# A change to a kernel

A Trainium2 kernel in raw Bass. Each change is traced through the code before it is run; then its result is given, and at the end why.

## The inputs

From the reference program:

~~~python
D_MODEL = 1024
BATCH = 1
SEQ = 256
DEPTH = 1
DEC_BATCH = 8
DEC_SEQ = 8
PAST_LEN = 2048
PAGE_SIZE = 128
MIX_WIDTH = D_MODEL
POOL_WIDTH = MIX_WIDTH // 2
POOL_WINDOWS = (2, 4, 8, 16)
POOL_GROUPS = len(POOL_WINDOWS)
POOL_GROUP_DIM = POOL_WIDTH // POOL_GROUPS
POOL_MAX = max(POOL_WINDOWS)
DN_WIDTH = MIX_WIDTH - POOL_WIDTH
DN_HEAD_DIM = 128
DN_HEADS = DN_WIDTH // DN_HEAD_DIM
CONV_W = 4
DN_CHUNK = 64
IN_WIDTH = POOL_WIDTH + 4 * DN_WIDTH + 2 * DN_HEADS
N_EXPERTS = 32
TOP_K = 4
D_FF = D_MODEL
SWIGLU_LIMIT = 7.0
SWIGLU_ALPHA = 1.702
MOE_BLOCK = 128
PLE_DIM = 256
NORM_EPS = 1e-6
kernel_name = "hybrid_pool_gdn_moe_ple_step"
~~~

The reference program's inputs, by name, type and shape:

~~~text
x_prompt: float32 [1, 256, 1024]
x_sample: float32 [8, 8, 1024]
state_pool: float32 [1, 8, 15, 512]
state_conv: float32 [1, 8, 3, 1536]
state_ssm: float32 [1, 8, 4, 128, 128]
p_prompt: float32 [1, 1, 256, 256]
p_sample: float32 [1, 8, 8, 256]
ln_mix: float32 [1, 1024]
w_in: float32 [1, 1024, 2568]
pool_w: float32 [1, 4, 128, 128]
pool_scale: float32 [1, 512]
conv_w: float32 [1, 4, 1536]
a_log: float32 [1, 4]
dt_bias: float32 [1, 4]
dn_norm: float32 [1, 128]
w_out: float32 [1, 1024, 1024]
ln_moe: float32 [1, 1024]
router_w: float32 [1, 1024, 32]
router_b: float32 [1, 32]
w_gate: float32 [1, 32, 1024, 1024]
b_gate: float32 [1, 32, 1024]
w_up: float32 [1, 32, 1024, 1024]
b_up: float32 [1, 32, 1024]
w_down: float32 [1, 32, 1024, 1024]
b_down: float32 [1, 32, 1024]
ln_ple: float32 [1, 1024]
w_ple_gate: float32 [1, 1024, 1024]
w_ple: float32 [1, 256, 1024]
final_norm: float32 [1024]
~~~

## The kernel

This version passes the check below. Parts that the changes do not touch are left out, as marked.

~~~python
from contextlib import ExitStack
import concourse.bass as bass
from concourse import mybir
F32 = mybir.dt.float32
I32 = mybir.dt.int32
BF16 = mybir.dt.bfloat16
ALU = mybir.AluOpType
ACT = mybir.ActivationFunctionType
AX_X = mybir.AxisListType.X
P = 128
D_MODEL = 1024
KT = D_MODEL // P
SEQ = 256
DB, DS = 8, 8
NSAMP = DB * DS
# ... lines 16 to 21 left out
PH = max(WINDOWS) - 1
HEADS = 4
CONV = 4
CH = CONV - 1
QKV_T = 3 * HEADS
IN_W = POOL_W + 4 * HEADS * P + 2 * HEADS
NB_IN = 5
E = 32
# ... lines 30 to 35 left out
CAP = 64
PAIRS = E // 2
TURNS = PAIRS // 2
MID = TURNS // 2
EPAD = E + 2
RING = 8
SLOT = 4096
CPM = 4
RPP = 4
CPP = 3 * CPM
NCH = PAIRS * CPP
TURN = 2 * CPP
# ... lines 48 to 51 left out
WIDE = 96
# ... lines 53 to 55 left out
IN_ORDER = [2, 1, 3, 0, 4]
# ... lines 57 to 63 left out
def aux_use(pair_half, k, first):
    return 13 * pair_half + k - (6 if first else 0)
def chain(eng, own):
    counts = {}
    def step(ins, s=None, value=None):
        s = own if s is None else s
        counts[s.name] = counts.get(s.name, 0) + 1
        ins.then_inc(s, 1)
        eng.wait_ge(s, counts[s.name] if value is None else value)
    return step
def trunk_kernel(nc, d, o):
    with ExitStack() as ctx:
        def sb(name, shape, dt=F32):
            return ctx.enter_context(nc.sbuf_tensor(name, shape, dt))
        def sem(name):
            return ctx.enter_context(nc.semaphore(name))
        ring = sb("ring", [P, RING, SLOT])
        X = sb("x_resid", [P, NT * D_MODEL])
        H = sb("h_region", [P, QKV_T * T])
        HT = sb("ht_region", [P, KT * T])
        Q = sb("q_region", [P, QKV_T * QEW])
# ... lines 85 to 96 left out
        wrout = sb("wrout", [P, KT, E])
# ... lines 98 to 111 left out
        epsb = sb("epsb", [P, 2])
# ... lines 113 to 122 left out
        hT = HT[:, :].rearrange("p (k t) -> p k t", k=KT)
# ... lines 124 to 127 left out
        wtail = Z[:, 1736:1992].rearrange("p (k c) -> p k c", k=KT)
# ... lines 129 to 151 left out
        oss = sm(150, 4)
# ... lines 153 to 156 left out
        poolw = ring[:, 5, 0:512].rearrange("p (g d) -> p g d", g=PG)
        clast = ring[:, 5, 512:512 + QKV_T * DB * CH].rearrange("p (c r) -> p c r", c=QKV_T)
        ulast = ring[:, 5, 800:800 + PG * NSAMP].rearrange("p (c r) -> p c r", c=PG)
# ... lines 160 to 170 left out
        scratch = [quads(X[:, :], P), quads(ring[:, 0, :], P), quads(hmid[:, :].bitcast(F32), NSAMP)]
# ... lines 172 to 178 left out
        oN = [scratch[0][5], scratch[1][5],
              ring[0:NSAMP, 0, 3072:3584].rearrange("p (h d) -> p h d", h=HEADS)]
        qS2 = ring[0:NSAMP, 0, 3584:4096].rearrange("p (h d) -> p h d", h=HEADS)
        s0 = ring[:, 7, :].rearrange("p (b h e) -> p b h e", b=DB, h=HEADS)
        tilepart = [(causal, ones, 0, P), (causal, ones, P, P), (segcausal, seg, SEQ, NSAMP)]
        st_conv = ring[0:DB * CH, 7, 0:QKV_T * P]
        st_pool = ring[0:DB * PH, 7, 1536:2048]
        vrows = ring[0:77, 7, 2048:2176]
        lnrows = ring[0:KT // RPP, 7, 2176:2176 + RPP * P]
        outrow = ring[:, 6, :]
        order = wrout[:, 0:2, :].rearrange("p k e -> p (k e)").bitcast(I32)[:, 0:EPAD]
        xg = HT[:, 0:1024]
        xgT = HT[:, 1024:2048].rearrange("p (k s) -> p k s", k=KT)
        ind = HT[0:3 * E, 2048:2176].bitcast(BF16).rearrange("p (b s) -> p b s", b=2)
        gbuf, ubuf, sbuf_, hidf = (Q[:, i * 1024:(i + 1) * 1024] for i in range(4))
        hidT = hidf.rearrange("p (k s) -> p k s", k=KT)
# ... lines 195 to 206 left out
        bias_w = ring[:, 6, 0:768].rearrange("p (m f) -> p m f", m=3)
        bias_p = [ring[:, 6, 768 + i * 384:1152 + i * 384].bitcast(BF16).rearrange("p (m f) -> p m f", m=3) for i in range(3)]
# ... lines 209 to 228 left out
        first = Q[:, 3512:3544]
        ordf = Q[:, 3544:3544 + EPAD]
        wple = ring[:, 0, 0:2048].rearrange("p (k f) -> p k f", k=2)
        pin = ring[:, 1, 0:768].rearrange("p (t f) -> p t f", t=NT)
        pT = ring[:, 1, 1024:1024 + 2 * T].rearrange("p (k t) -> p k t", k=2)
        wpg = ring[:, 2:4, :].rearrange("p s (k f) -> p (s k) f", k=4)
        ppb = ring[:, 4, 0:3072].rearrange("p (t f) -> p t f", t=NT)
        sg3 = Q[:, 0:3072].rearrange("p (t f) -> p t f", t=NT)
        fnb = ring[:, 1, 2048:3072]
        vecs_in = sem("vecs_in")
        lnmix_in = sem("lnmix_in")
        x_in = [sem(f"x_in{t}") for t in range(NT)]
        win_in = [sem(f"win_in{b}") for b in range(NB_IN)]
        wtail_in = sem("wtail_in")
        smalls_in = sem("smalls_in")
        hist_in = sem("hist_in")
        wout_in = sem("wout_in")
        s0_in = sem("s0_in")
        xagain_in = [sem(f"xagain_in{t}") for t in range(NT)]
        bias_in = sem("bias_in")
        bias_split = sem("bias_split")
        bias_ready = sem("bias_ready")
        wrout_in = sem("wrout_in")
        h3_zero = sem("h3_zero")
        h_gathered = sem("h_gathered")
        hi_cast = sem("hi_cast")
        mid_cast = sem("mid_cast")
        rest = sem("rest")
        low = sem("low")
        s0_scaled = sem("s0_scaled")
        chunk_in = [sem(f"chunk_in{c}") for c in range(TURN)]
        ovch_in = [sem(f"ovch_in{c}") for c in range(OV_CHUNKS)]
        wpg_in = sem("wpg_in")
# ... lines 262 to 267 stand in the diff
        ov_used = sem("ov_used")
        ov_filled = [sem(f"ov_filled{b}") for b in range(2)]
        ov_drained = [sem(f"ov_drained{b}") for b in range(2)]
        win_used = sem("win_used")
        filled = [sem(f"filled{b}") for b in range(8)]
        drained = [sem(f"drained{b}") for b in range(8)]
        consts = sem("consts")
        h_ready = sem("h_ready")
        ext_zero = sem("ext_zero")
        acc_ready = sem("acc_ready")
        ct_ready = sem("ct_ready")
        sq_ready = sem("sq_ready")
        sq_used = sem("sq_used")
        kq_rows = sem("kq_rows")
        kq_packed = sem("kq_packed")
        d_ready = sem("d_ready")
        v_step = sem("v_step")
        a_step = sem("a_step")
        g_step = sem("g_step")
        v_mark = sem("v_mark")
        a_mark = sem("a_mark")
        VM = {n: i + 1 for i, n in enumerate(
            ["bat", "ba", "sp_in", "g", "gcs", "nkq", "tok"] + [f"diff{t}" for t in range(NT)] + [f"U{t}" for t in range(NT)]
            + ["kd", "kS2", "os0", "rs0", "os2", "rs2", "os1", "rs1", "x20", "S2", "x22", "S0", "r0", "r2", "sel0", "m80", "x21a", "sse", "sel2", "m82",
               "x21b", "ssel02", "r1", "sel1", "m81", "ssel1", "sgat", "table"]
            + [f"moe{t}" for t in range(NT)] + [f"h3{t}" for t in range(NT)]
# ... lines 294 to 333 left out
        for n in (["vecA"] + [f"hT{t}{hf}" for t in range(NT) for hf in range(2)]
                  + ["pr8", "vec", "sc", "sp", "pr9", "ba", "pr10", "pr11", "bar", "pr4", "pr5", "pr6", "pr7",
                     "pr12", "nkq", "pr13", "pr14", "pr15", "gcs", "egs", "pr0", "tok", "pr1", "pr2", "pr3"]
                  + [f"{m}{t}" for t in range(NT) for m in ("G", "kk", "qk")]
# ... lines 338 to 384 left out
        chunk_src = {"g": d["w_gate"][0], "u": d["w_up"][0], "d": d["w_down"][0]}
        def load_chunk(eng, c, pair_experts, s):
            cc = c % CPP
            r = cc % CPM // 2 * RPP * P
            w = chunk_src["gud"[cc // CPM]][bass.ds(pair_experts[cc % 2], 1)]
            eng.dma_start(slot(c), w[:, r:r + RPP * P, :].rearrange("a (p k) f -> p (a k) f", p=P)).then_inc(s, 16)
        def slot(c):
            return ring[:, c % RING, :].rearrange("p (k f) -> p k f", k=RPP)
        def load_half(eng, c, pair_experts, part, s):
            cc = c % CPP
            r = cc % CPM // 2 * RPP * P
            w = chunk_src["gud"[cc // CPM]][bass.ds(pair_experts[cc % 2], 1)]
            rows = w[:, r:r + RPP * P, :].rearrange("a (p k) f -> p (a k) f", p=P)
            eng.dma_start(slot(c)[:, 2 * part:2 * part + 2], rows[:, 2 * part:2 * part + 2]).then_inc(s, 16)
        def ov_chunk(e, c):
            w = chunk_src["gud"[c // 2]][bass.ds(e, 1)]
            r = (c % 2) * 4 * P
            return w[:, r:r + 4 * P, :].rearrange("a (p k) f -> p (a k) f", p=P)
        def aux_base(b, first):
            return base[b] if first else base[b] - 3
        block = ctx.enter_context(nc.Block())
        @block.sync
        def _(sp):
            for t, (t0, n) in enumerate(TILES):
                src = d["x_prompt"][0, t0:t0 + n] if t < 2 else d["x_sample"].rearrange("b s d -> (b s) d")
                sp.dma_start(x3[0:n, t, :], src).then_inc(x_in[t], 16)
            def load_win(i):
                b = IN_ORDER[i]
# ... lines 413 to 419 stand in the diff
                sp.dma_start(vrows[r:r + k, :], d[n][0].rearrange("(k p) -> k p", p=P)).then_inc(vecs_in, 16)
                r += k
            sp.dma_start(vrows[r:r + CONV * QKV_T, :],
                         d["conv_w"][0].rearrange("j (c p) -> (j c) p", p=P)).then_inc(vecs_in, 16)
            sp.dma_start(lnrows, d["ln_moe"][0].rearrange("(c w) -> c w", w=RPP * P)).then_inc(vecs_in, 16)
            sp.dma_start(st_conv, d["state_conv"][0].rearrange("b r c -> (b r) c")).then_inc(hist_in, 16)
            sp.dma_start(st_pool, d["state_pool"][0].rearrange("b r c -> (b r) c")).then_inc(hist_in, 16)
            for m, n in enumerate(("b_gate", "b_up", "b_down")):
                sp.dma_start(bias_w[:, m, :], d[n][0].rearrange("e (q f) -> (e q) f", q=4)).then_inc(bias_in, 16)
            sp.wait_ge(small_zero, 1)
            sp.dma_start(wtail[:, :, 0:8], d["w_in"][0, :, NB_IN * 512:IN_W].rearrange("(k p) c -> p k c", p=P)
                         ).then_inc(wtail_in, 16)
            sp.dma_start(alog, d["a_log"][0:1, :].broadcast_to([P, HEADS])).then_inc(smalls_in, 16)
            sp.dma_start(dtb, d["dt_bias"][0:1, :].broadcast_to([P, HEADS])).then_inc(smalls_in, 16)
            sp.dma_start(brow[:, :], d["router_b"][0:1, :].broadcast_to([P, E])).then_inc(smalls_in, 16)
            for i in range(1, NB_IN):
                load_win(i)
            sp.wait_ge(bias_split, 1)
            for i in range(3):
                for q in range(4):
                    sp.dma_start(bias3[i * E:(i + 1) * E, :].rearrange("e (m q f) -> e m q f", m=3, q=4)[:, :, q],
                                 bias_p[i][q::4]).then_inc(bias_ready, 16)
            sp.dma_start(wrout[:, :, :], d["router_w"][0].rearrange("(k p) e -> p k e", p=P)).then_inc(wrout_in, 16)
            sp.dma_start(poolw, d["pool_w"][0].rearrange("g c e -> c g e")).then_inc(poolw_in, 16)
            is_drained(sp, "vecA"), is_drained(sp, "vec"), is_drained(sp, "sc"), is_drained(sp, "sp")
            sp.dma_start(s0, d["state_ssm"][0].rearrange("b h d e -> d b h e")).then_inc(s0_in, 16)
            for c in range(1, 5):
                sp.wait_ge(win_used, c + 1)
                load_chunk(sp, c, (0, 1), chunk_in[c])
# ... lines 449 to 456 left out
            sp.dma_start(ring[:, 5, :].rearrange("p (k f) -> p k f", k=4),
                         d["w_out"][0, 0:512].rearrange("(k p) f -> p k f", p=P)).then_inc(wout_in, 16)
            sp.wait_ge(hist_stored, 16 * 4)
            sp.dma_start(ring[:, 6, :].rearrange("p (k f) -> p k f", k=4),
# ... lines 461 to 463 left out
                t0, n = TILES[t]
                src = d["x_prompt"][0, t0:t0 + n] if t < 2 else d["x_sample"].rearrange("b s d -> (b s) d")
                sp.dma_start(x3[0:n, t, :], src).then_inc(xagain_in[t], 16)
            is_drained(sp, "oT2"), is_drained(sp, "oT1")
            load_chunk(sp, 0, (0, 1), chunk_in[0])
            sp.wait_ge(s0_stored, 16)
            load_chunk(sp, 7, (0, 1), chunk_in[7])
            is_filled(sp, "op11")
            load_chunk(sp, 5, (0, 1), chunk_in[5])
            load_chunk(sp, 6, (0, 1), chunk_in[6])
            def experts_of(pair):
                return [sp.value_load(order[0:1, bass.ds(pair * 2 + a_, 1)], min_val=0, max_val=E - 1) for a_ in range(2)]
            def pair_loads(turn, half):
                es = experts_of(turn * 2 + half)
                for c in range(CPP):
                    cc = half * CPP + c
                    sp.wait_ge(chunk_used, turn * (2 * TURN) + used(cc - RING))
                    load_chunk(sp, cc, es, chunk_in[cc])
            def turn_loads(lo, hi):
                with sp.Fori(lo, hi - 1) as i:
                    pair_loads(i, 1)
                    pair_loads(i + 1, 0)
                if hi < TURNS:
                    pair_loads(hi - 1, 1)
                    return
# ... lines 489 to 507 stand in the diff
            sp.nop().then_inc(ov_used, OV_CHUNKS)
            n_ov = sp.value_load(ov_n[0:1, 0:1], min_val=0, max_val=OV_MAX)
            def overflow_block(j):
                e = sp.value_load(ov_e[0:1, bass.ds(j, 1)], min_val=0, max_val=E - 1)
                for c in range(OV_CHUNKS):
                    sp.wait_ge(chunk_used, 2 * MID * TURN + used(c - RING))
                    sp.wait_ge(ov_used, j * OV_CHUNKS + c + 1)
                    sp.dma_start(ring[:, c, :].rearrange("p (k f) -> p k f", k=RPP), ov_chunk(e, c)
                                 ).then_inc(ovch_in[c], 16)
            with sp.If(n_ov > 0):
                with sp.Fori(0, OV_MAX) as j:
                    with sp.If(j < n_ov):
                        overflow_block(j)
            es = experts_of(2 * MID)
            for c in range(RING):
                sp.wait_ge(chunk_used, 2 * MID * TURN + used(c - RING))
                if c < OV_CHUNKS:
                    sp.wait_ge(ov_used, n_ov * OV_CHUNKS + (c + 1))
                    sp.nop().then_inc(slot_back, 1)
                load_chunk(sp, c, es, chunk_in[c])
            for c in range(RING, CPP):
                sp.wait_ge(chunk_used, 2 * MID * TURN + used(c - RING))
                load_chunk(sp, c, es, chunk_in[c])
            turn_loads(MID, TURNS)
            sp.wait_ge(chunk_used, 2 * (NCH - CPM))
# ... lines 533 to 543 left out
            for hf, name in enumerate(("yout2a", "yout2")):
                sp.wait_ge(v_mark, VM[name])
                cs = slice(hf * 512, (hf + 1) * 512)
# ... lines 547 to 551 left out
        def _(pool):
            step = chain(pool, g_step)
            g = nc.gpsimd
            step(g.memset(epsb[:, 0:1], EPS))
            step(g.memset(epsb[:, 1:2], float(P) * EPS))
# ... lines 557 to 591 left out
            for part in range(3):
                rows = slice(part * E, (part + 1) * E)
                step(g.tensor_copy(ident3[rows, :], ident[rows, part * E:part * E + EPAD]))
# ... lines 595 to 638 left out
        def _(act):
# ... lines 640 to 644 left out
            act.dma_start(vrows[0:KT, :], d["ln_mix"][0].rearrange("(k p) -> k p", p=P)).then_inc(lnmix_in, 16)
            act.wait_ge(small_zero, 1)
            step(a.activation(oss[:, 1:2], small[:, 0:1], ACT.Sqrt))
            copy(vecs[:, 0:KT], bank("vecA")[:, 0:KT], "vecA")
            for t, (t0, n) in enumerate(TILES):
# ... lines 650 to 652 left out
                step(a.activation(rstd[0:n, t:t + 1], ss[0:n, t:t + 1], ACT.Sqrt, bias=epsb[0:n, 0:1]), a_mark, AM[f"ssa{t}"])
            copy(vecs[:, KT:85], bank("vec")[:, KT:85], "vec")
# ... lines 655 to 664 left out
                step(ins, dsem("sp") if c == PG - 1 else None, uses["sp"][1] + 1)
# ... lines 666 to 672 left out
            def evacuate(c):
# ... lines 674 to 679 left out
                v, cc, hist = (ue, c, PH) if c < 4 else (qe, c - 4, CH)
                step(a.activation(prompt_cols(v, cc, hist), src[:, 0:SEQ], ACT.Copy))
                step(a.activation(sample_cols(v, cc, hist), src[:, SEQ:T].rearrange("p (b s) -> p b s", b=DB),
                                  ACT.Copy), dsem(name), uses[name][1] + 1)
            for c in (8, 9, 10, 11, 4, 5, 6, 7):
# ... lines 685 to 687 left out
                if c == 4:
# ... lines 689 to 694 left out
                    step(a.activation(tmp12[:, :, :], tmp12[:, :, :], ACT.Ln, bias=1.0), a_mark, AM["lg"])
# ... lines 696 to 721 left out
            step(a.activation(oss[:, 1:2], epsb[:, 0:1], ACT.Exp))
# ... lines 723 to 759 left out
            step(a.activation(oss[:, 1:2], epsb[:, 0:1], ACT.Sqrt))
# ... lines 761 to 782 left out
            step(a.activation(rstd[:, 0:1], ss[:, 0:1], ACT.Sqrt, bias=epsb[:, 0:1]), a_mark, AM["ss20"])
# ... lines 784 to 792 left out
            step(a.activation(rstd[0:NSAMP, 2:3], ss[0:NSAMP, 2:3], ACT.Sqrt, bias=epsb[0:NSAMP, 0:1]), a_mark, AM["ss22"])
            copy(hT[:, :, SEQ:T], bank("rT2").rearrange("p (k t) -> p k t", k=KT), "rT2")
# ... lines 795 to 801 left out
            step(a.activation(rstd[:, 1:2], ss[:, 1:2], ACT.Sqrt, bias=ssb), a_mark, AM["ss21b"])
# ... lines 803 to 809 left out
            def turn_body(i, first=False, last=False):
                for half in range(2):
                    final = last and half == 1
# ... lines 813 to 815 left out
                    def aux(k, out, width=512):
                        l = aux_use(half, k, first)
                        b, m = 6 + l % 2, l // 2
                        done = aux_base(b, first) + 1 + m + i * 13
                        act.wait_ge(filled[b], done)
                        lstep(a.activation(out, PS[:, b, 0:width], ACT.Copy), drained[b], done)
                    act.wait_ge(g_act, i * 2 + half + 2)
                    lstep(a.activation(sbuf_, gbuf, ACT.Sigmoid, scale=ALPHA), sig_act, i * 2 + half + 1)
                    if not final:
                        aux(6, xg[:, 0:512])
                        aux(7, xg[:, 512:1024])
                        aux(8, SgT[1 - half].rearrange("p t s -> p (t s)"), 384)
                    for hf in range(2):
                        cs = slice(hf * 512, (hf + 1) * 512)
                        if final:
# ... lines 831 to 833 left out
                    act.wait_ge(chunk_used, i * (2 * TURN) + 2 * (half + 1) * CPP)
                    lstep(a.activation(ybuf, PS[:, 4:6, :].rearrange("p b f -> p (b f)"), ACT.Copy),
                          y_act, i * 2 + half + 2)
# ... lines 837 to 846 left out
            turn_body(0, first=True)
# ... lines 848 to 850 left out
            def overflow_block(j):
# ... lines 852 to 861 left out
                a.activation(sbuf_, gbuf, ACT.Sigmoid, scale=ALPHA).then_inc(ovs_act, 1)
# ... lines 863 to 869 left out
                ovaux(9, xg[:, 512:1024], PS[:, 7, :])
                ovaux(18, SgT[0][:, 0:2, :], PS[:, 6, 0:256].rearrange("p (t s) -> p t s", t=2))
                ovaux(19, SgT[0][:, 2, :], PS[:, 7, 0:128], last=True)
            with act.If(n_ov > 0):
                with act.Fori(0, OV_MAX) as j:
                    with act.If(j < n_ov):
                        overflow_block(j)
            turns(MID, TURNS - 1)
            turn_body(TURNS - 1, last=True)
            copy(pT[:, 0, :], bank("pT0")[:, 0:T], "pT0")
            copy(pT[:, 1, :], bank("pT1")[:, 0:T], "pT1")
            for t, (t0, n) in enumerate(TILES):
                act.wait_ge(v_mark, VM[f"moe{t}"])
                step(a.activation(h3[0:n, t, :], x3[0:n, t, :], ACT.Square, scale=ROOT_D, accum_out=ss[0:n, t:t + 1]))
                step(a.activation(rstd[0:n, t:t + 1], ss[0:n, t:t + 1], ACT.Sqrt, bias=epsb[0:n, 0:1]),
                     a_mark, AM[f"ss3{t}"])
            for t in range(2):
                for hf in range(2):
                    copy(ppb[:, t, hf * 512:(hf + 1) * 512], bank(f"pp{t}{hf}"), f"pp{t}{hf}")
            copy(ppb[:, 2, 0:512], bank("pp20"), "pp20")
            for t in range(2):
                for hf in range(2):
                    nm = f"pg{t}{hf}"
                    is_filled(act, nm)
                    step(a.activation(sg3[:, t, hf * 512:(hf + 1) * 512], bank(nm), ACT.Sigmoid), dsem(nm), uses[nm][1] + 1)
# ... lines 895 to 900 stand in the diff
            act.wait_ge(v_mark, VM["y2a"])
            step(a.activation(h3[0:NSAMP, 2, 0:512], x3[0:NSAMP, 2, 0:512], ACT.Square, scale=ROOT_D,
                              accum_out=ss[0:NSAMP, 2:3]), a_mark, AM["ss42a"])
            act.wait_ge(v_mark, VM["y2b"])
            step(a.activation(h3[0:NSAMP, 2, 512:1024], x3[0:NSAMP, 2, 512:1024], ACT.Square, scale=ROOT_D,
                              accum_out=ssb[0:NSAMP]))
            act.wait_ge(v_mark, VM["sse2"])
            step(a.activation(rstd[0:NSAMP, 2:3], ss[0:NSAMP, 2:3], ACT.Sqrt, bias=ssb[0:NSAMP]), a_mark, AM["ss42"])
        @block.tensor
        def _(pe):
            mm = nc.tensor.matmul
            seen = [0] * 8
            def fill(name):
                b, k = uses[name]
                assert k == seen[b], (name, k, seen[b])
                seen[b] += 1
                can_fill(pe, name)
                return PS[:, b, :]
            def tr(out, in_):
                n = in_.shape[0]
                return nc.tensor.transpose(out, in_, ident[0:n, 0:n])
            pe.wait_ge(consts, 1)
            pe.wait_ge(lnmix_in, 16)
            tr(fill("vecA")[:, 0:KT], vrows[0:KT, :]).then_inc(fsem("vecA"), 1)
            def turn_vectors():
# ... lines 926 to 928 left out
                for k in range(RPP):
                    ins = tr(ps[:, 77 + k:85:RPP], lnrows[:, k::RPP])
# ... lines 931 to 939 left out
                last.then_inc(fsem("sp"), 1)
            def transposes(prefix, ready=None, order=range(NT)):
                for t in order:
# ... lines 943 to 947 left out
                    for hf in range(2):
                        ps = fill(f"{prefix}{t}{hf}")
                        for k in range(4):
                            c0 = (hf * 4 + k) * P
                            last = tr(ps[:, k * n:(k + 1) * n], h3[0:n, t, c0:c0 + P])
# ... lines 953 to 956 left out
                    is_drained(pe, f"hT{t}{hf}")
            def gate_inputs():
                pe.wait_ge(wtail_in, 16)
                ps = fill("ba")
                mm(ps[:, 0:T], zerob[:, 0:P], zerob[:, 0:T], start=True, stop=False, skip_group_check=True)
                for k in range(KT):
                    c0 = 32 * (k % 4)
                    last = mm(ps[c0:c0 + 32, 0:T], wtail[:, k, :], hT[:, k, :], start=False, stop=(k >= 4),
                              tile_position=(0, c0), skip_group_check=True)
                last.then_inc(fsem("ba"), 1)
            def token_scalars(name, src, pick):
                ps = fill(name)
                for t, (t0, n) in enumerate(TILES):
                    last = mm(ps[0:n, t * 8:(t + 1) * 8], src[:, t0:t0 + n], pick, start=True, stop=True)
                last.then_inc(fsem(name), 1)
            def sums(ps, half):
                for h in range(HEADS):
                    last = mm(ps[32 * h:32 * h + 32, 0:T], onesab[:, half, :], sqb[h], start=False, stop=(half == 1),
                              tile_position=(0, 32 * h), skip_group_check=True)
                return last
            def project(c):
                i = IN_ORDER.index(c // 4)
                if c % 4 == 0:
                    pe.wait_ge(win_in[i], 16)
                w = ring[:, i, :].rearrange("p (k c) -> p k c", k=KT)
# ... lines 982 to 987 stand in the diff
                if c % 4 == 3:
                    is_filled(pe, name)
                    pe.nop().then_inc(win_used, 1)
            project(8)
            turn_vectors()
            project(9)
            gate_inputs()
            project(10)
            project(11)
            pe.wait_ge(consts, 3)
            pe.wait_ge(v_mark, VM["bat"])
            token_scalars("bar", bat, sel8[:, :])
            for c in (4, 5, 6, 7, 12):
                project(c)
            nps = fill("nkq")
            mm(nps[:, 0:T], zerob[:, 0:P], zerob[:, 0:T], start=True, stop=False, skip_group_check=True)
            pe.wait_ge(sq_ready, 4)
            sums(nps, 0).then_inc(sq_used, 1)
            for c in (13, 14, 15):
                project(c)
            pe.wait_ge(sq_ready, 8)
            sums(nps, 1).then_inc(fsem("nkq"), 1)
            pe.wait_ge(v_mark, VM["g"])
            ps = fill("gcs")
            for t, (L, one, t0, n) in enumerate(tilepart):
# ... lines 1013 to 1031 left out
            for t, (L, one, t0, n) in enumerate(tilepart):
                per_head(f"G{t}", n, n, lambda h: gl[0:n, t, h:h + 1].broadcast_to([n, n]), lambda h: L[0:n, 0:n])
                per_head(f"kk{t}", n, n, lambda h: ct[:, 4 + h, t0:t0 + n], lambda h: ct[:, 4 + h, t0:t0 + n])
# ... lines 1035 to 1071 left out
            for t, (t0, n) in enumerate(TILES):
# ... lines 1073 to 1077 left out
                if t < 2:
                    pre, c0 = (("kN", 4), ("vN", 8))[t]
                    for u, (u0, m) in enumerate(TILES):
                        ps = fill(f"{pre}{u}")
                        for h in range(HEADS):
                            last = tr(ps[0:m, h * P:(h + 1) * P], ct[:, c0 + h, u0:u0 + m])
# ... lines 1084 to 1087 left out
            for s in range(1, LEVELS):
                ts = [t for t in range(NT) if t < 2 or s < 3]
                for t in ts:
# ... lines 1091 to 1096 left out
                    if s == LEVELS - 1:
# ... lines 1098 to 1102 left out
                        continue
                    per_head(f"P{s}{t}", n, n, lambda h: sc[2][:, h, :], lambda h: sc[4][:, h, :])
                for t in ts:
# ... lines 1106 to 1110 left out
                    if s == LEVELS - 1:
# ... lines 1112 to 1116 left out
                        continue
# ... lines 1118 to 1125 left out
            def state_update(h):
                pe.wait_ge(vmasked, h + 1)
                for q in range(2):
                    nm = f"ns{h}{'ab'[q]}"
                    rows = slice(q * NSAMP // 2, (q + 1) * NSAMP // 2)
                    mm(fill(nm), kN[rows, 2, h, :], vmb[rows, h % 2].rearrange("p b d -> p (b d)"), start=True, stop=True
                       ).then_inc(fsem(nm), 1)
            wo = ring[:, 5:7, :].rearrange("p s (k f) -> p (s k) f", k=4)
            def full_product(prefix, t, w):
                t0, n = TILES[t]
                if n == P:
                    for hf in range(2):
                        ps = fill(f"{prefix}{t}{hf}")
                        for k in range(KT):
                            last = mm(ps, hT[:, k, t0:t0 + n], w[:, k, hf * 512:(hf + 1) * 512],
                                      start=(k == 0), stop=(k == KT - 1))
# ... lines 1142 to 1144 left out
                for k in range(KT):
                    for hf in range(2):
                        last = mm(halves[hf], hT[:, k, t0:t0 + n], w[:, k, hf * 512:(hf + 1) * 512],
                                  start=(k == 0), stop=(k == KT - 1))
                        if k == KT - 1:
                            last.then_inc(fsem(f"{prefix}{t}{hf}"), 1)
            def projection_part(t, hf, ks, ps):
                t0, n = TILES[t]
                for k in ks:
                    last = mm(ps, hT[:, k, t0:t0 + n], wo[:, k, hf * 512:(hf + 1) * 512],
                              start=(k == 0), stop=(k == KT - 1))
                if KT - 1 in ks:
                    last.then_inc(fsem(f"op{t}{hf}"), 1)
            def turn_raw(name, t, ks):
                t0, n = TILES[t]
                ps = fill(name)
                for i, k in enumerate(ks):
                    last = tr(ps[:, i * n:(i + 1) * n], x3[0:n, t, k * P:(k + 1) * P])
                last.then_inc(fsem(name), 1)
            def logits(t):
                t0, n = TILES[t]
                ps = fill(f"lg{t}")
                for k in range(KT):
                    last = mm(ps[0:n, 0:E], hT[:, k, t0:t0 + n], wrout[:, k, :], start=(k == 0), stop=(k == KT - 1))
# ... lines 1169 to 1233 left out
            def gather(k0, fills):
                for hf in range(2):
                    ps, sm_ = fills(k0 + hf)
                    for t in range(NT):
                        for i, part in enumerate(h_parts):
                            last = mm(ps, Sselb[:, t, :], part(t)[:, hf * 512:(hf + 1) * 512],
                                      start=(t == 0 and i == 0), stop=(t == NT - 1 and i == 2))
                    last.then_inc(sm_, 1)
            def turn(k0, fills, src):
                for hf in range(2):
                    ps, sm_ = fills(k0 + hf)
                    for k in range(4):
                        c0 = hf * RPP * P
                        last = tr(ps[:, k * P:(k + 1) * P], src[:, c0 + k:c0 + RPP * P:RPP])
# ... lines 1248 to 1261 left out
            for c0, last_one in ((0, strictb), (E, onesb)):
                mm(ps[:, c0:c0 + E], onesb[:, :], selb[:, 0, :], start=True, stop=False)
                mm(ps[:, c0:c0 + E], onesb[:, :], selb[:, 2, :], start=False, stop=False)
                last = mm(ps[:, c0:c0 + E], last_one[:, :], selb[:, 1, :], start=False, stop=True)
# ... lines 1266 to 1270 left out
            for hf, nm in enumerate(("ga", "gb")):
                is_drained(pe, nm)
                ps = fill(("xta", "xtb")[hf])
                c0 = hf * RPP * P
                for k in range(4):
                    last = tr(ps[:, k * P:(k + 1) * P], xg[:, c0 + k:c0 + RPP * P:RPP])
# ... lines 1277 to 1289 left out
            def turn_body(i, n_ov=None, first=False, last=False):
                if True:
                    for half in range(2):
                        pair = i * 2 + half
                        final = last and half == 1
                        width = P // 4 if final else CAP
                        def aux(k):
                            l = aux_use(half, k, first)
                            b, m = 6 + l % 2, l // 2
                            pe.wait_ge(drained[b], aux_base(b, first) + m + i * 13)
                            return PS[:, b, :], filled[b]
                        def scatter_before(ks):
                            for k in ks:
                                t, hf = k // 2, k % 2
                                n = TILES[t][1]
                                ps, sm_ = aux(k)
                                mm(ps[0:n, :], SgT[1 - half][:, t, 0:n], ybuf[:, hf * 512:(hf + 1) * 512],
                                   start=True, stop=True).then_inc(sm_, 1)
                        def turn_hidden(hf):
                            ps = fill(f"hd{hf}")
                            for k in range(4):
                                c1 = hf * RPP * P
                                ins = tr(ps[:, k * P:(k + 1) * P], ubuf[:, c1 + k:c1 + RPP * P:RPP])
                            ins.then_inc(fsem(f"hd{hf}"), 1)
                        def rows_turned():
                            for b in (6, 7):
                                pe.wait_ge(drained[b], aux_base(b, first) + i * 13 + half * ((4 if b == 6 else 3) if first
                                                                                           else (7 if b == 6 else 6)))
                        def product(c0, b0, lhs, bias, operand=None):
                            for hf in range(2):
                                mm(PS[:, b0 + hf, :], ind[:, half, :],
                                   biases[bias][:, hf * 512:(hf + 1) * 512], start=True, stop=False, skip_group_check=True)
                            if operand:
                                operand()
# ... lines 1324 to 1329 stand in the diff
                                for kk in range(RPP):
                                    k = (c - c0) // 2 * RPP + kk
                                    if kk == 2 and bias == 2 and half == 0:
                                        pe.wait_ge(first_half[(c - c0) // 2], 32)
# ... lines 1334 to 1339 stand in the diff
                                    for hf in range(2):
                                        for s0_ in range(0, P, width):
                                            a_ = s0_ // (WIDE if width < CAP else CAP)
                                            ins = mm(PS[s0_:s0_ + width, b0 + hf, :], lhs[:, k, s0_:s0_ + width],
                                                     w[a_][:, kk, hf * 512:(hf + 1) * 512],
# ... lines 1345 to 1350 stand in the diff
                        if n_ov is not None and half == 0:
                            for s in ov_drained:
                                pe.wait_ge(s, n_ov * OV_USES + 1)
                        pe.wait_ge(g_act, pair + 1)
                        product(0, 0, xgT, 0, rows_turned)
                        pe.wait_ge(y_act, pair + 1)
                        if not (first and half == 0):
                            scatter_before(range(0, 4) if final else range(0, 6))
                        pe.wait_ge(up_act, pair + 1)
                        product(CPM, 2, xgT, 1)
                        if final:
                            scatter_before(range(4, 6))
                            pe.wait_ge(g_act, pair + 2)
                            pe.wait_ge(hid_act, pair + 1)
                            turn_hidden(0)
                        else:
                            pe.wait_ge(pair_sel, pair + 2)
                            pe.wait_ge(low, NT)
                            gather(6, aux)
                            ps, sm_ = aux(8)
                            for t in range(NT):
                                ins = tr(ps[:, t * P:(t + 1) * P], Sgat[:, t, :])
                            ins.then_inc(sm_, 1)
                            pe.wait_ge(hid_act, pair + 1)
                            turn(9, aux, ubuf)
                            turn(11, aux, xg)
                        product(2 * CPM, 4, hidT, 2)
# ... lines 1378 to 1386 left out
            turn_body(0, first=True)
# ... lines 1388 to 1395 left out
            def overflow_block(j):
# ... lines 1397 to 1400 left out
                def ovproduct(c0, b0, lhs, bias):
                    for hf in range(2):
                        mm(PS[:, b0 + hf, :], ind[:, 0, :],
                           biases[bias][:, hf * 512:(hf + 1) * 512], start=True, stop=False)
                    for c in range(c0, c0 + 2):
                        pe.wait_ge(ovch_in[c], j * 16 + 16)
                        w = ring[:, c, :].rearrange("p (k f) -> p k f", k=4)
                        for kk in range(4):
                            k = (c - c0) * 4 + kk
                            for hf in range(2):
                                last = mm(PS[:, b0 + hf, :], lhs[:, k, :], w[:, kk, hf * 512:(hf + 1) * 512],
                                          start=False, stop=(k == KT - 1))
# ... lines 1413 to 1458 left out
            for t in range(2):
                t0, n = TILES[t]
                for hf in range(2):
                    cs = slice(hf * 512, (hf + 1) * 512)
# ... lines 1463 to 1481 left out
            sample_product("pg20", hT, wpg, KT)
        @block.vector
        def _(dve):
# ... lines 1485 to 1545 left out
            mark(v.memset(oss[:, 0:1], 0.0), "bat")
# ... lines 1547 to 1576 left out
            mark(v.memset(oss[:, 0:1], 0.0), "nkq")
# ... lines 1578 to 1583 left out
            mark(v.memset(oss[:, 0:1], 0.0), "tok")
# ... lines 1585 to 1588 left out
            step(v.tensor_tensor(wrout[:, :, :], wrout[:, :, :],
                                 vec("ln_moe", 0, KT).unsqueeze(2).broadcast_to([P, KT, E]), ALU.mult))
# ... lines 1591 to 1618 left out
            for t, (L, one, t0, n) in enumerate(tilepart):
# ... lines 1620 to 1622 left out
                is_filled(dve, f"kk{t}")
                drain(v.tensor_tensor(N, ps4(f"kk{t}", n, n), D, ALU.mult), f"kk{t}")
# ... lines 1625 to 1633 left out
            for t, (t0, n) in enumerate(TILES):
                is_filled(dve, f"T{t}")
                drain(v.tensor_copy(scratch[t][4], ps4(f"T{t}", n, n)), f"T{t}")
                if t == 0:
# ... lines 1638 to 1640 left out
                    mark(v.memset(oss[:, 0:1], 0.0), "kd")
# ... lines 1642 to 1653 left out
            for s in range(1, LEVELS):
                ts = [t for t in range(NT) if t < 2 or s < 3]
                for t in ts:
                    n = TILES[t][1]
                    is_filled(dve, f"P{s}{t}")
                    if s == LEVELS - 1:
                        drain(v.tensor_copy(scratch[t][5][64:P, :, 0:64], ps4(f"P{s}{t}", P, P)[64:P, :, 0:64]), f"P{s}{t}")
                        continue
# ... lines 1662 to 1664 left out
                for t in ts:
                    n = TILES[t][1]
                    for nm, m in ((f"Q{s}{t}", 4), (f"QT{s}{t}", 3)):
                        if nm in uses:
                            is_filled(dve, nm)
                            if s == LEVELS - 1:
                                corner = scratch[t][m][0:64, :, 64:P]
                                drain(v.tensor_tensor(corner, corner, ps4(nm, P, P)[0:64, :, 64:P], ALU.subtract), nm)
                                continue
# ... lines 1674 to 1763 left out
            drain(v.tensor_copy(oss[:, 0:1], bank("S2")[:, 0:1]), "S2")
# ... lines 1765 to 1770 left out
            mark(v.memset(oss[:, 0:1], 0.0), "S0")
# ... lines 1772 to 1798 left out
            def select(half, es, wide=CAP):
                cols = ((0, wide), (wide, P))
                def match(a_):
                    (c0, c1), e = cols[a_], es[a_]
                    io = iotaf[:, 1:c1 - c0 + 1].unsqueeze(1).broadcast_to([P, NT, c1 - c0])
                    rv = rank[:, bass.ds(e, 1), :].rearrange("p a t -> p (a t)").unsqueeze(2).broadcast_to([P, NT, c1 - c0])
                    return v.tensor_tensor(Sselb[:, :, c0:c1], io, rv, ALU.is_equal)
                def weigh(a_):
                    (c0, c1), e = cols[a_], es[a_]
                    ev = gate[:, bass.ds(e, 1), :].rearrange("p a t -> p (a t)").unsqueeze(2).broadcast_to([P, NT, c1 - c0])
                    return v.tensor_tensor(Sgat[:, :, c0:c1], Sselb[:, :, c0:c1], ev, ALU.mult)
                def mark_expert(a_):
                    (c0, c1), e = cols[a_], es[a_]
                    return v.tensor_copy(ind[:, half, c0:c1], ident3[:, bass.ds(e, 1)].broadcast_to([3 * E, c1 - c0]))
                return match, weigh, mark_expert
            def experts_of(pair):
                return [dve.value_load(order[0:1, bass.ds(pair * 2 + a_, 1)], min_val=0, max_val=E) for a_ in range(2)]
# ... lines 1816 to 1827 left out
            for a_ in range(2):
                cols = slice(a_ * CAP, (a_ + 1) * CAP)
                ins = v.tensor_tensor(Sgat[:, :, cols], Ssel[:, :, cols],
                                      gate[:, a_, :].unsqueeze(2).broadcast_to([P, NT, CAP]), ALU.mult)
                mark(ins, "sgat") if a_ else step(ins)
# ... lines 1833 to 1856 left out
            step(v.tensor_tensor(first, onehot[:, 0, :], onehot[:, 1, :], ALU.subtract))
            step(v.tensor_scalar(first, first, float(WIDE - CAP), float(CAP), ALU.mult, ALU.add))
            for bi in range(2):
                step(v.tensor_scalar(ovec[:, :, bi], first, float(bi * P), None, ALU.add))
# ... lines 1861 to 1880 left out
            def turn_body(i, first=False, last=False):
                if True:
                    VPP = 7
                    for half in range(2):
                        pair = i * 2 + half
                        final = last and half == 1
                        cnt_ = [0]
                        def lstep(ins):
                            cnt_[0] += 1
                            k = half * VPP + cnt_[0]
# ... lines 1891 to 1895 left out
                        def aux(k, op, *args):
                            l = aux_use(half, k, first)
                            b, m = 6 + l % 2, l // 2
                            done = aux_base(b, first) + 1 + m + i * 13
                            dve.wait_ge(filled[b], done)
                            lmark(op(*args), drained[b], done)
                        def auxbank(k):
                            return PS[:, 6 + aux_use(half, k, first) % 2, :]
                        def add_rows(ks):
                            for k in ks:
# ... lines 1906 to 1911 left out
                        if not final:
                            match, weigh, mark_expert = select(1 - half, experts_of(pair + 1),
                                                               WIDE if last and half == 0 else CAP)
                            lstep(match(0)), lstep(match(1)), lstep(weigh(0)), lstep(weigh(1))
                        if not (first and half == 0):
                            add_rows(range(0, 4) if final else range(0, 6))
                        dve.wait_ge(chunk_used, i * (2 * TURN) + 2 * (half * CPP + CPM))
                        lmark(v.tensor_scalar(gbuf, PS[:, 0:2, :].rearrange("p b f -> p (b f)"), LIMIT, None, ALU.min),
                              g_act, pair + 2)
                        if not final:
                            lstep(mark_expert(0))
                            lmark(mark_expert(1), pair_sel, pair + 2)
                        dve.wait_ge(chunk_used, i * (2 * TURN) + 2 * (half * CPP + 2 * CPM))
                        if final:
                            dve.wait_ge(sig_act, pair + 1)
                            for hf in range(2):
                                cs = slice(hf * 512, (hf + 1) * 512)
# ... lines 1929 to 1945 left out
            turn_body(0, first=True)
# ... lines 1947 to 2018 left out
            for t in range(2):
                for hf in range(2):
                    cs = slice(hf * 512, (hf + 1) * 512)
# ... lines 2022 to 2042 left out
            for hf, name in enumerate(("yout2a", "yout2")):
                cs = slice(hf * 512, (hf + 1) * 512)
                mark(v.scalar_tensor_tensor(out=h3[0:NSAMP, 2, cs], in0=x3[0:NSAMP, 2, cs], scalar=rstd[0:NSAMP, 2:3],
                                            in1=fnb[0:NSAMP, cs], op0=ALU.mult, op1=ALU.mult), name)
_INS = ['x_prompt', 'x_sample', 'state_pool', 'state_conv', 'state_ssm', 'p_prompt', 'p_sample', 'ln_mix', 'w_in',
        'pool_w', 'pool_scale', 'conv_w', 'a_log', 'dt_bias', 'dn_norm', 'w_out', 'ln_moe', 'router_w', 'router_b',
        'w_gate', 'b_gate', 'w_up', 'b_up', 'w_down', 'b_down', 'ln_ple', 'w_ple_gate', 'w_ple', 'final_norm']
# ... lines 2050 to 2067 left out
~~~

## The check

Each version is built for the chip and then run in the instruction-level simulator with its race detector on. The run must end, and the outputs must be finite and agree with the reference within bounds. A version can fail by a data race, a semaphore race, a deadlock, NaN or inf, wrong values, a read of memory that it has not written, or a refusal by the build. The simulator fills memory that was never written with NaN and refuses most reads of bytes that still belong to an earlier tile.

## Change 1, to the kernel above

~~~diff
--- before.py
+++ after.py
@@ -262,6 +262,9 @@
         tail_in = sem("tail_in")
         fnb_in = sem("fnb_in")
         out_done = sem("out_done")
+        quarter_used = sem("quarter_used")
+        quarter_in = sem("quarter_in")
+        up_half = [sem(f"up_half{c}") for c in range(2)]
         first_half = [sem(f"first_half{c}") for c in range(CPM // 2)]
         last_half = [sem(f"last_half{c}") for c in range(CPM)]
         chunk_used = sem("chunk_used")
@@ -413,7 +416,11 @@
                 sp.dma_start(ring[:, i, :].rearrange("p (k c) -> p k c", k=KT),
                              d["w_in"][0, :, b * 512:(b + 1) * 512].rearrange("(k p) c -> p k c", p=P)
                              ).then_inc(win_in[i], 16)
-            load_win(0)
+            w0 = ring[:, 0, :].rearrange("p (k c) -> p k c", k=KT)
+            c0 = IN_ORDER[0] * 512
+            for ks in (slice(0, KT // 2), slice(KT // 2, KT)):
+                sp.dma_start(w0[:, ks], d["w_in"][0, :, c0:c0 + 512].rearrange("(k p) c -> p k c", p=P)[:, ks]
+                             ).then_inc(win_in[0], 16)
             r = KT
             for n in ("ln_moe", "ln_ple", "pool_scale", "dn_norm"):
                 k = d[n].shape[1] // P
@@ -489,19 +496,35 @@
                 es = experts_of(2 * hi - 1)
                 for c in range(CPP, TURN):
                     sp.wait_ge(chunk_used, (hi - 1) * (2 * TURN) + used(c - RING))
-                    if c < TURN - CPM:
+                    if c < TURN - CPM - 2:
                         load_chunk(sp, c, es, chunk_in[c])
+                    elif c % 2 and c < TURN - CPM:
+                        load_half(sp, c - 1, es, 0, chunk_in[c - 1])
+                        load_half(sp, c, es, 0, chunk_in[c])
+                        load_half(sp, c - 1, es, 1, up_half[0])
+                        load_half(sp, c, es, 1, up_half[1])
                     elif c % 2:
                         load_half(sp, c - 1, es, 0, chunk_in[c - 1])
                         load_half(sp, c, es, 0, chunk_in[c])
                         load_half(sp, c - 1, es, 1, last_half[c - 1 - TURN])
                         load_half(sp, c, es, 1, last_half[c - TURN])
+            def load_row(c, kk, s):
+                cc = c % CPP
+                r = cc % CPM // 2 * RPP * P
+                rows = d["w_down"][0][cc % 2:cc % 2 + 1, r:r + RPP * P, :].rearrange("a (p k) f -> p (a k) f", p=P)
+                sp.dma_start(slot(c)[:, kk:kk + 1], rows[:, kk:kk + 1]).then_inc(s, 16)
+            for cc in (RING, RING + 1):
+                sp.wait_ge(quarter_used, cc - RING + 1)
+                load_row(cc, 0, quarter_in)
             for c in range(RING, CPP):
                 if c % 2:
                     continue
                 for part, after in ((0, half_used), (1, used)):
                     for cc in (c, c + 1):
                         sp.wait_ge(chunk_used, after(cc - RING))
+                        if part == 0 and c == RING:
+                            load_row(cc, 1, chunk_in[cc])
+                            continue
                         load_half(sp, cc, (0, 1), part, chunk_in[cc] if part == 0 else first_half[(cc - RING) // 2])
             sp.wait_ge(v_mark, VM["table"])
             turn_loads(0, MID)
@@ -895,6 +918,7 @@
                 act.wait_ge(v_mark, VM[f"y{t}"])
                 step(a.activation(h3[:, t, :], x3[:, t, :], ACT.Square, scale=ROOT_D, accum_out=ss[:, t:t + 1]))
                 step(a.activation(rstd[:, t:t + 1], ss[:, t:t + 1], ACT.Sqrt, bias=epsb[:, 0:1]), a_mark, AM[f"ss4{t}"])
+            step(a.activation(oss[:, 1:2], epsb[:, 0:1], ACT.Sigmoid))
             is_filled(act, "pg20")
             step(a.activation(sg3[:, 2, 0:512], bank("pg20"), ACT.Sigmoid), a_mark, AM["sg2"])
             step(a.activation(oss[:, 1:2], epsb[:, 0:1], ACT.Sqrt))
@@ -982,6 +1006,8 @@
                 name = f"pr{c}"
                 ps = fill(name)
                 for k in range(KT):
+                    if c == 4 * IN_ORDER[0] and k == KT // 2:
+                        pe.wait_ge(win_in[0], 32)
                     last = mm(ps[:, 0:T], w[:, k, (c % 4) * P:(c % 4 + 1) * P], hT[:, k, :],
                               start=(k == 0), stop=(k == KT - 1))
                 last.then_inc(fsem(name), 1)
@@ -1324,6 +1350,8 @@
                             for c in range(c0, c0 + CPM, 2):
                                 if final and bias == 2:
                                     is_drained(pe, f"hd{(c - c0) // 2}")
+                                if first and half == 0 and bias == 2 and c == c0:
+                                    pe.wait_ge(quarter_in, 32)
                                 for a_ in range(2):
                                     pe.wait_ge(chunk_in[half * CPP + c + a_], i * 16 + 16)
                                 w = [slot(half * CPP + c + a_) for a_ in range(2)]
@@ -1334,6 +1362,9 @@
                                     if kk == 2 and bias == 2 and final and c == c0:
                                         pe.wait_ge(hid_act, pair + 2)
                                         turn_hidden(1)
+                                    if kk == 2 and bias == 1 and final and c > c0:
+                                        for a_ in range(2):
+                                            pe.wait_ge(up_half[a_], 16)
                                     if kk == 2 and bias == 2 and half and last:
                                         for a_ in range(2):
                                             pe.wait_ge(last_half[c - c0 + a_], 16)
@@ -1345,6 +1376,8 @@
                                                      start=False, stop=(k == KT - 1),
                                                      skip_group_check=True,
                                                      **({"tile_position": (0, s0_)} if width < CAP else {}))
+                                            if first and half == 0 and bias == 0 and c == 0 and kk == 0 and hf == 1:
+                                                ins.then_inc(quarter_used, 1)
                                             if kk % 2 and hf == 1 and s0_ + width in (CAP if width == CAP else WIDE, P):
                                                 ins.then_inc(chunk_used, 1)
                         pe.wait_ge(pair_sel, pair + 1)
~~~

### Trace

1. Hunks in order.
 - Semaphores: adds `quarter_used`, `quarter_in` and `up_half[0..1]`, four more.
 - Sync, first w_in block: `load_win(0)` becomes two DMAs into `ring[:, 0]`, k 0..3 and k 4..7, both incrementing `win_in[0]` by 16.
 - Sync, last turn: chunks 18 and 19 are loaded in halves, the second halves on `up_half`.
 - Sync, first down chunks 8 and 9: row 0 goes on `quarter_in` and row 1 on `chunk_in[8]`/`chunk_in[9]`.
 - Scalar: one Sigmoid into `oss[:, 1:2]`.
 - Tensor: new waits on `win_in[0]` at 32, on `quarter_in` at 32 and on `up_half` at 16, plus an increment of `quarter_used`.

2. Semaphore space. The printed lists hold, among others, 24 `chunk_in`, 16 `filled`/`drained`, 5 `win_in`, 3 `x_in`, 3 `xagain_in` and several dozen singles. That is below the 256 on the core, of which some are reserved, though some declarations are left out. Four more do not look like a refusal.

3. The split w_in load, addresses. `IN_ORDER[0]` is 2, so `c0 = 1024` on sync. `w0` is [128, 8, 512]. The first DMA fills `w0[:, 0:4]` and the second `w0[:, 4:8]`, and the source is sliced by the same `ks`. The shapes are [128, 4, 512] on both sides, with contiguous runs of 512. Together they cover what `load_win(0)` covered. The addresses are right.

4. The split w_in load, counts. Sync issues DMA A (k 0..3) and then DMA B (k 4..7), both with `.then_inc(win_in[0], 16)` and nothing between them. Tensor runs `project(8)`: `i = IN_ORDER.index(2) = 0`, and `c % 4 == 0` gives `pe.wait_ge(win_in[i], 16)`. It then multiplies k = 0..3, which read A's bytes. At k = 4, with `c == 4 * IN_ORDER[0] == 8`, it waits for 32 and reads B's bytes.
 Is 16 proof that A has landed? The final value is 32, made of A's 16 and B's 16. Value 16 can be A complete, B complete, or a mixture of both.

5. Does issue on one queue order the two? The Trainium skill's DMA page says completion is not FIFO per issuing engine. Each of up to 16 engines posts its own +1 after its own data. It warns by name of two in-flight DMAs sharing one semaphore, where a threshold for the earlier one passes on the later one's early increments, and stale data was seen. Here the outer dim is 128 partitions, so k = 16 for both DMAs. Engine 0 may have posted for A and B while engine 15 has posted for neither. Nothing between A and B makes B wait for A, and no line before the first matmul makes Tensor wait for more than 16. The wait at 32 is sound, being the full sum, and closes the reads of k 4..7. The reads of k 0..3 rest on a wait that either DMA's increments can meet.

6. Do the other shared semaphores on the printed lines have this shape? `first_half[...]` takes two DMAs and is waited at 32, the total. `hist_stored` is waited at `16 * 4`, and `x_in[t]` is one per tile. `last_half` is one per chunk. `chunk_in[c]` takes one DMA per turn, and the next is issued only after `chunk_used` shows Tensor has consumed the earlier one. So the printed partial thresholds on DMA semaphores have one DMA outstanding each. Only `win_in[0]` has two outstanding with a threshold for one.

7. `quarter_used`. In the first turn, half 0, bias 0, c = 0, kk = 0, the order is hf 0 (s0_ 0, 64), then hf 1 (s0_ 0, 64). The increment comes at hf 1: value 1 after the last read of slot 0 row 0, value 2 after that of slot 1 row 0. Sync waits `cc - RING + 1`: 1 for chunk 8 (slot 0), 2 for chunk 9 (slot 1). One engine increments and matmuls complete in order, so each value has one meaning. `kk % 2` is 0 there, so no instruction also carries `chunk_used`.

8. `load_row`. For cc = 8: `cc % CPP // ...` gives r = 0, expert 0; for 9, expert 1, r = 0. `rows[:, kk:kk+1]` and `slot(c)[:, kk:kk+1]` are both [128, 1, 1024]. Row 0 uses `quarter_in`, waited at 32 with two DMAs, the total. Row 1 is issued after `half_used(0)` or `half_used(1)`, whose definition is left out; its existing use frees rows 0 and 1 together. Row 1 adds 16 to `chunk_in[8]` and `chunk_in[9]`, as the replaced half load did, so `i * 16 + 16` keeps its meaning. Rows 2 and 3 stay on `first_half`. Tensor waits for `quarter_in` before the kk loop at `c == c0`, bias 2. All four rows are covered.

9. Could those waits hang? Sync reaches `quarter_used` after issuing chunks 0..7. Tensor's first product needs chunks 0 and 1 only to reach the increment. There is no cycle.

10. `up_half`. The tail runs c = 12..23. For c < 18 it loads whole chunks. At c = 18 it only waits; at c = 19 it waits, then loads halves 18/0, 19/0, 18/1, 19/1 into slots 2 and 3. The two waits, on chunks 10 and 11, have both passed, so both slots are free. Tensor in the final half has `c0 = 4`, c = 6, bias 1: chunk index 12 + 6 = 18. It waits `chunk_in[18]` and `chunk_in[19]` for rows 0 and 1, then `up_half[0]` and `up_half[1]` at 16 at kk = 2. Each `up_half` has one DMA. `turn_loads` returns early for `hi < TURNS`, so the tail runs once. Chunks 20..23 still use indices -4..-1 of `last_half`, as before. The waits on chunks 10 and 11 depend on half 0's down product, which precedes, so no cycle appears.

11. Scalar's Sigmoid reads `epsb[:, 0:1]`, written by GpSimd's memset, and writes `oss[:, 1:2]`, which the Sqrt two lines later also writes. `step` waits after it. The DVE marks on these lines write `oss[:, 0:1]`, another column. It only brings the table switch forward, and no value is consumed.

12. Weighing. The row, half and Sigmoid changes close on their own lines. The one fault is in `project(8)`, the first projection: `wait_ge(win_in[0], 16)` with two unordered DMAs each adding 16. It exists on every schedule as an ambiguous wait, and comes before everything else changed. If the simulator lands A first, the values would be right and only the race detector would object. The forecast is that it reports a semaphore race on `win_in[0]`. The remaining doubt is whether it treats one queue's DMAs as completing in order.

Verdict before the run: it fails with a semaphore race (chance of passing: 25 in 100).

### Result

The version failed with a semaphore race.

~~~text
SemaphoreRace: PE (I-2031) waits for semaphore $105 win_in0 >= 16, which can be met by SP (I-55) (incremented it to 16) and also by SP (I-56) (incremented it to 32): on hardware the wait may pass after either.
~~~

## Trying a fix

Steps 4 and 5 found it: SP's I-55 and I-56 are the two half loads, and PE's wait for `win_in0` >= 16 can be met by either. Each half needs its own semaphore; no other printed threshold has this shape.

~~~diff
--- before.py
+++ after.py
@@ -266,4 +266,5 @@
         quarter_in = sem("quarter_in")
         up_half = [sem(f"up_half{c}") for c in range(2)]
+        win_half = sem("win_half")
         first_half = [sem(f"first_half{c}") for c in range(CPM // 2)]
         last_half = [sem(f"last_half{c}") for c in range(CPM)]
@@ -419,7 +420,7 @@
             w0 = ring[:, 0, :].rearrange("p (k c) -> p k c", k=KT)
             c0 = IN_ORDER[0] * 512
-            for ks in (slice(0, KT // 2), slice(KT // 2, KT)):
+            for ks, s in ((slice(0, KT // 2), win_in[0]), (slice(KT // 2, KT), win_half)):
                 sp.dma_start(w0[:, ks], d["w_in"][0, :, c0:c0 + 512].rearrange("(k p) c -> p k c", p=P)[:, ks]
-                             ).then_inc(win_in[0], 16)
+                             ).then_inc(s, 16)
             r = KT
             for n in ("ln_moe", "ln_ple", "pool_scale", "dn_norm"):
@@ -1008,5 +1009,5 @@
                 for k in range(KT):
                     if c == 4 * IN_ORDER[0] and k == KT // 2:
-                        pe.wait_ge(win_in[0], 32)
+                        pe.wait_ge(win_half, 16)
                     last = mm(ps[:, 0:T], w[:, k, (c % 4) * P:(c % 4 + 1) * P], hT[:, k, :],
                               start=(k == 0), stop=(k == KT - 1))
~~~

Each semaphore now has one DMA and one full count of 16, so `project(8)` reads k 0..3 after the first half and k 4..7 after the second. Projections 9 to 11 follow on the same engine. One more semaphore is declared, and left-out declarations keep the exact total unknown. A later fault in the row loads or `up_half` could still be hidden, but their printed counts close. A pass is likely. Chance of passing: 86 in 100.

The patched version passed the check.

The pass confirms that a semaphore per half removes the race, and that the build had room for one more; the patched version was not run on a chip. The patch cures the fault and keeps the early start on k 0..3. "Each half needs its own semaphore" is too strong: waiting for 32 before k = 0 would also close it, giving up that overlap. The row, half-chunk and Sigmoid hunks ran only together.

## Why change 1 failed

A wait meant for one of several DMAs in flight needs a semaphore that the others do not increment, or the others' increments ordered after the wait or after the increments that it counts, or it must be for the full sum. The Trainium skill's DMA page gives the reason: completion is not FIFO per issuing engine. Before the change, `load_win(0)` was one DMA, so 16 was its full count. A chip could be harmed as well; stale k 0..3 weights in this kernel: not run.

The trace in hindsight. The forecast was right, and by the true cause; steps 4 and 5 decided it.

Two small slips: step 8 quotes `cc % CPP // ...` where `load_row` has `r = cc % CPM // 2 * RPP * P`, which does give 0 for 8 and 9; and step 11 says "the Sqrt two lines later", but that Sqrt is the third line after the added Sigmoid. Both conclusions stand.

Step 8 rests on the left-out `half_used`, and step 10's "on chunks 10 and 11" on the left-out `used`. Step 2 left the semaphore total open.

The message settles step 12's doubt: the checker does not take one queue's DMAs as completing in order. The patched version keeps the row, half-chunk and Sigmoid edits, and the simulator run found no fault in them.

To carry over. When one DMA is split in two so that its consumer can start on the first part, check that a wait for that part counts a semaphore which the second DMA does not increment; on a shared one, the second DMA's increments must be ordered after the wait or after the first DMA's increments, or the wait must be for the full sum.
